# A change to a kernel

A Trainium2 kernel in raw Bass. Each change is traced through the code before it is run; then its result is given, and at the end why.

## The inputs

From the reference program:

~~~python
D_MODEL = 1024
BATCH = 1
SEQ = 512
DEPTH = 1
CTX_LEN = 256
GRID_W = 64
CHUNK = 64
EPS = 1e-6
GLA_HEADS = 4
GLA_DK = 64
GLA_DV = 128
GLA_INNER = GLA_HEADS * GLA_DV
GLA_RANK = 16
GLA_GATE_NORM = 16.0
SSD_HEADS = 8
SSD_P = 64
SSD_N = 64
SSD_GROUPS = 2
SSD_INNER = SSD_HEADS * SSD_P
SSD_CONV_DIM = SSD_INNER + 2 * SSD_GROUPS * SSD_N
CONV_K = 3
D_MIX = GLA_INNER + SSD_INNER
D_FF = -(-8 * D_MODEL // (3 * 256)) * 256
PROJ_SIZES = (GLA_HEADS * GLA_DK, GLA_HEADS * GLA_DK, GLA_INNER, GLA_INNER, 2 * GLA_RANK,
              SSD_INNER, SSD_CONV_DIM, 2 * SSD_HEADS)
D_IN_PROJ = sum(PROJ_SIZES)
PROJ_SPLITS = tuple(int(s) for s in np.cumsum(PROJ_SIZES)[:-1])
DEPTH_2 = 2
N_BRANCH = 4
BRANCH_WIDTH = 256
HEAD_DIM = 64
N_HEADS = BRANCH_WIDTH // HEAD_DIM
MLA_Q_RANK = 256
MLA_KV_RANK = 128
MLA_NOPE_DIM = 64
MLA_ROPE_DIM = 32
MLA_V_DIM = BRANCH_WIDTH // N_HEADS
ROPE_BASE = 10000.0
CONV_CH = BRANCH_WIDTH
CONV_WIDTH = 31
FORGET_BIAS_INIT = 3.0
TOP_K = 2
def setup_inputs(seed=0):
    out = dict(first_inputs(seed))
    for name, value in second_inputs(seed + 1).items():
        if name != "x":
            out[name + "_2"] = value
    return out
def setup_inputs(seed=0):
    import zlib
    import numpy as np
    out = dict(_drawn_inputs(seed))
    spreads = {}
    factors = {'conv_b': 4.02,
     'gla_bg_f': 2.769,
     'gla_bg_b': 2.969,
     'b_gate_2': 8.0,
     'b_forget_2': 56.232,
     'mla_q_norm_2': 8.0,
     'mla_kv_norm_2': 8.0,
     'conv_b_2': 6.546,
     'conv_ln_g_2': 7.291,
     'conv_ln_b_2': 8.0,
     'b_router_group_2': 4.623,
     'b_router_expert_2': 6.121}
    for name, (base, spread) in spreads.items():
        noise = np.random.default_rng([zlib.crc32(name.encode()), seed]).standard_normal(out[name].shape)
        drawn = base * np.exp(spread * noise) if base else spread * noise
        out[name] = jnp.asarray(drawn.astype(out[name].dtype))
    for name, factor in factors.items():
        out[name] = (out[name] * factor).astype(out[name].dtype)
    return out
~~~

## The kernel

This version passes the check below. Parts that the changes do not touch are left out, as marked.

~~~python
from contextlib import ExitStack, contextmanager
import numpy as np
import concourse.bass as bass
from concourse import mybir
F32 = mybir.dt.float32
F32R = mybir.dt.float32r
I32 = mybir.dt.int32
U32 = mybir.dt.uint32
ALU = mybir.AluOpType
ACT = mybir.ActivationFunctionType
AX = mybir.AxisListType
P = 128
D = 1024
KD = D // P
LAT, CTX = 512, 256
LT, CT = LAT // P, CTX // P
NT = LT + CT
HB = 512
# ... lines 19 to 29 left out
LAYERS = 2
# ... lines 31 to 37 left out
NE, EF = 32, 256
GROUPS, PER_GROUP = 4, 8
CAP = 80
OVER = (2 * LAT - 1) // CAP
XBLK = NE + OVER
MORE = (LAT - 1) // CAP
NEG = -1.0e30
# ... lines 45 to 53 left out
def build(nc, t):
    with ExitStack() as ctx:
# ... lines 56 to 61 left out
        def S(name):
            table = ring_sems if name in RING else layer_sems if inside["now"] else block_sems
            if name not in table:
                spare = [s for n, s in block_sems.items() if n not in taken] if table is layer_sems else []
                if spare:
                    n = next(n for n in block_sems if n not in taken)
                    taken.add(n)
                    table[name] = block_sems[n]
                else:
                    table[name] = ctx.enter_context(nc.semaphore(name if table is not layer_sems else "layer_" + name))
            return table[name]
# ... lines 73 to 83 left out
        ps = ctx.enter_context(nc.psum_tensor("banks", [P, 8, HB], F32))
        x_res = sb("x_res", [P, LT, D])
# ... lines 86 to 93 left out
        ident_r = sb("ident", [P, P], F32R)
        ident = ident_r[:, :].bitcast(F32)
        u_le = sb("u_le", [P, P])
        u_ge = sb("u_ge", [P, P])
        u_lt = sb("u_lt", [P, P])
        n_gt = sb("n_gt", [P, P])
        ones = sb("ones", [P, P])
# ... lines 101 to 107 left out
        stat = sb("stat", [P, 64])
# ... lines 109 to 128 left out
        def mm(out, pairs):
            pairs = list(pairs)
            for i, (l, r) in enumerate(pairs):
                last = nc.tensor.matmul(out, l, r, start=(i == 0), stop=(i == len(pairs) - 1))
            return last
# ... lines 134 to 189 left out
        def A(at, *shape):
            return cut(at, *shape)[0]
        def A_r(at, *shape):
            return cut(at, *shape, of=arena_r)[0]
# ... lines 194 to 277 left out
        def consts_pool(pool):
            g = nc.gpsimd
            ident, causal = A(24000, P), A(24128, P)
# ... lines 281 to 440 left out
        def turn_pe(pe, name, src, tiles, need, bank0=0, nk=KD, nb=TURN_BANKS):
# ... lines 442 to 453 left out
        def turn_act(act, name, tiles, write, bank0=0, nk=KD):
# ... lines 455 to 469 left out
        def modulated(chunk):
            def write(k, t0, w, src):
                r = 48 if t0 >= LT else 0
                return nc.scalar.activation(hT[:, k, t0 * P:t0 * P + w], src, ACT.Identity,
                                            scale=cols[:, r + 8 * (chunk + 1) + k:r + 8 * (chunk + 1) + k + 1],
                                            bias=cols[:, r + 8 * chunk + k:r + 8 * chunk + k + 1])
# ... lines 476 to 481 left out
        tok_of = lambda i: slice(i * P, (i + 1) * P)
# ... lines 483 to 1049 left out
        def post_tile(dve, name, y, i_post, i):
# ... lines 1051 to 1057 left out
            V.tensor_tensor(x_res[:, i, :], x_res[:, i, :], y[:, i, :], ALU.add).then_inc(S(name + "_x"), 1)
        def out_act(act):
# ... lines 1060 to 1067 left out
            for i in range(LT):
# ... lines 1069 to 1077 left out
                nc.scalar.activation(stat[:, 20 + i:21 + i], stat[:, i:i + 1], ACT.Sqrt, bias=eps_a[:, :], scale=1.0 / D).then_inc(S("ffn_rms"), 1)
# ... lines 1079 to 1083 left out
        def out_dve(dve):
            V = nc.vector
            def hat(i):
# ... lines 1087 to 1089 left out
                V.tensor_scalar(xf_hat[:, i, :], x_res[:, i, :], stat[:, 24 + i:25 + i], None, ALU.mult).then_inc(S("ffn_hat"), 1)
            def parts(i):
                for b in range(2):
# ... lines 1093 to 1096 left out
                    V.tensor_tensor(hT_r[:, at, tok_of(i)], hT[:, at, tok_of(i)], up_x_all[:, at, tok_of(i)].bitcast(F32), ALU.subtract).then_inc(S("up_x_lo"), 1)
# ... lines 1098 to 1116 left out
        def up_pe(pe):
            pe.wait_ge(S("up_x_lo"), 2 * LT)
            for u in range(UP):
                for q in range(4):
                    pe.wait_ge(S("unit_lo"), 4 * u + q + 1)
                    for f in range(2):
# ... lines 1123 to 1125 left out
                        for m in range(2):
                            c0 = 256 * m + P * f
# ... lines 1128 to 1225 left out
        ln_row = A(4096, 2, D)
# ... lines 1227 to 1250 left out
        sb_mask = A_r(17980, P)
# ... lines 1252 to 1256 left out
        f_row = A_r(17468, LAT)
        f_pick = A_r(4608, H2, P)
        fox_p = A(16384, 2, LAT)
        fox_pt = [A(6144, LT, LAT), A(8192, LT, LAT)]
        px_hi = [A_r(1024 + LAT * k, LAT) for k in range(4)] + [A_r(19516 + LAT * k, LAT) for k in range(4)]
        px_lo = [A_r(3072 + LAT * k, LAT) for k in range(2)] + [A_r(20540 + LAT * k, LAT) for k in range(2, KD)]
        gx_hi = [A_r(20480 + LAT * k, LAT) for k in range(KD)]
        w_br = A(6144, 4, 2, D)
        merged = A(14336, KD, LAT)
        mg_hi = A_r(6144, KD, LAT)
        mg_lo = A_r(14336, KD, LAT)
        gate_s = A(18432, 2, LAT)
        yT_lo = A_r(0, 4, 2, LAT)
# ... lines 1270 to 1304 stand in the diff
        ove_f = A(7932, OVER)
        ove_i = A(7944, OVER).bitcast(I32)
        go_f = A(7956, 2)
        go_i = A(7958, 2).bitcast(I32)
# ... lines 1309 to 1322 stand in the diff
        xt_lo = hT_all_r[:, 4096:4096 + 2 * KD * CAP].rearrange("p (c k n) -> p c k n", c=2, k=KD)
        ew_hi = hT_all_r[:, 0:4096].rearrange("p (h s k n) -> p h s k n", h=2, s=2, k=4)
        e_sil = hT_all[0:CAP, 5376:5376 + 2 * EF].rearrange("p (c n) -> p c n", c=2)
        e_h = A(23624, 2, EF)[0:CAP]
        ht_hi = A_r(12040, 2, 2, CAP)
        ht_lo = A_r(24136, 2, 2, CAP)
        dn_hi = A_r(0, 2, D)
        dn_hi_last = hT_all_r[:, 0:2 * D].rearrange("p (f n) -> p f n", f=2)
        yb = A(12360, 2, D)[0:CAP]
        comb = A(14408, LT, 2, D)
        e_diag = A(22600, 2 * LT, P)
        rope = sb("rope", [P, 2, LT, RD])
        iota = sb("iota", [P, CAP])
        tok_f = sb("tok_f", [P, 2 * LT])
        seen_over = sb("seen_over", [P, 1])
        past = sb("past", [P, 2, MORE])
# ... lines 1339 to 1361 left out
        def yb_open_pool(pool):
            for c in range(2):
                nc.gpsimd.dma_start(y_rows[2 * LAT:2 * LAT + 1, 0:P], ident[0:1, :]).then_inc(S(f"yb_out{c}"), 16)
# ... lines 1365 to 1372 left out
        def rope_pe(pe):
            pe.wait_ge(S("pos_float"), 1)
            nc.tensor.transpose(ps[:, 6, 0:LT], pos_f[:, :], ident[0:LT, 0:LT]).then_inc(S("pos_acc"), 1)
# ... lines 1376 to 1398 left out
        def at_layer(name, lay):
            return t[name][bass.ds(lay, 1)]
        const_rows = ((0, "mla_q_norm_2", 2), (2, "mla_kv_norm_2", 1), (3, "b_gate_2", 32), (97, "conv_b_2", 2),
                      (99, "conv_ln_g_2", 2), (101, "conv_ln_b_2", 2))
        def layer_const_act(act, lay, j):
            if j < len(const_rows):
                r, name, n = const_rows[j]
                act.dma_start(rows_tmp[r:r + n, :], at_layer(name, lay).rearrange("a (k p) -> (a k) p", p=P)).then_inc(S("rows_in"), 16)
            elif j == len(const_rows):
                act.dma_start(rows_tmp[35:97, :], at_layer("conv_w_2", lay).rearrange("a w (k p) -> (a w k) p", p=P)).then_inc(S("rows_in"), 16)
            else:
                act.dma_start(f_bias[:, :], at_layer("b_forget_2", lay).broadcast_to([P, H2])).then_inc(S("rows_in"), 16)
# ... lines 1411 to 1421 left out
        def mla_pe(pe, R):
            def z0_tile(i):
                if i >= 2:
                    pe.wait_ge(S("z0_hat"), i - 1)
                mm(ps[:, 4 + i % 2, 0:420], [(hT[:, k, tok_of(i)], slot(N_Z0)[:, k, 0:420]) for k in range(KD)]).then_inc(S("z0_acc"), 1)
# ... lines 1427 to 1433 left out
            def uq_tile(i):
# ... lines 1435 to 1437 left out
                mm(ps[:, 2, 0:384], [(cq_t[:, k, tok_of(i)], slot(N_UQ)[:, k, 0:384]) for k in range(2)]).then_inc(S("uq_acc"), 1)
                mm(ps[:, 3, :], [(ckv_t[:, tok_of(i)], slot(N_UQ)[:, 2, :])]).then_inc(S("uq_acc"), 1)
# ... lines 1440 to 1456 left out
            nc.tensor.transpose(ps[:, 7, 0:103], rows_tmp[0:103, :], ident[0:103, 0:103]).then_inc(S("c2_acc"), 1)
# ... lines 1458 to 1475 left out
        def mla_act(act, lay):
            A_ = nc.scalar.activation
            def z0_root(i):
# ... lines 1479 to 1484 left out
                A_(stat[:, 8 + 2 * i:10 + 2 * i], stat[:, 2 * i:2 * i + 2], ACT.Sqrt, bias=eps_b[:, :]).then_inc(S("z0_rms"), 1)
# ... lines 1486 to 1500 left out
            def q_turned(i):
                act.wait_ge(S("mqk_acc"), 2 * i + 1)
                A_(mq_t[0:MD, :, tok_of(i)], ps[0:MD, 6, :].rearrange("p (h n) -> p h n", n=P), ACT.Copy).then_inc(S("mqk_qfree"), 1)
# ... lines 1504 to 1610 left out
        def soft_pe(pe, nm, q, k, v, p, pt, row=None):
# ... lines 1612 to 1812 left out
        def conv_mean_pe(pe):
            pe.wait_ge(S("f_row_out"), 2)
            mm(ps[:, SMALL_BANK, :], [(ones[:, :], c_acc[:, k, :]) for k in range(2)]).then_inc(S("cv_mean"), 1)
        def conv_var_pe(pe):
            pe.wait_ge(S("cv_sq"), 1)
            mm(ps[:, SMALL_BANK, :], [(ones[:, :], c_sq[:, k, :]) for k in range(2)]).then_inc(S("cv_var"), 1)
# ... lines 1819 to 1825 left out
        def conv_root_act(act):
# ... lines 1827 to 1829 left out
            nc.scalar.activation(c_rs, c_rs, ACT.Exp, scale=-0.5).then_inc(S("cv_std"), 1)
        def conv_hat_dve(dve):
            dve.wait_ge(S("cv_std"), 1)
            nc.vector.tensor_tensor(c_acc, c_acc, c_rs[:, None, :].to_broadcast([P, 2, LAT]), ALU.mult).then_inc(S("glu_hat"), 1)
        def conv_silu_act(act):
            act.wait_ge(S("glu_hat"), 1)
            for k in range(2):
                nc.scalar.activation(yT[:, 2, k, :], c_acc[:, k, :], ACT.Silu, scale=c2[:, 99 + k:100 + k],
                                     bias=c2[:, 101 + k:102 + k])
# ... lines 1839 to 1846 left out
        def fsum_dve(dve):
            dve.wait_ge(S("f_row_out"), 1)
            nc.vector.scalar_tensor_tensor(f_row[F_LOW:F_ROWS, :], ps[0:H2, SMALL_BANK, :], -1.0, f_row[0:H2, :].bitcast(F32), ALU.mult, ALU.subtract).then_inc(S("f_row_out"), 1)
# ... lines 1850 to 1857 left out
        def sb_pe(pe):
            def logits(s):
                r, k, q0 = sb_step(s)
                if s >= 2:
                    pe.wait_ge(S("sb_own"), s - 1)
                for e in range(2):
                    bank = ps[:, sb_bank(s) + e, :]
                    nc.tensor.matmul(bank[:, q0:LAT], s_k[:, r, tok_of(k)], s_q[:, 2 * r + e, q0:LAT], start=True, stop=False)
                    last = nc.tensor.matmul(bank[:, q0:q0 + P], ident_r[:, :], sb_mask, start=False, stop=True)
                last.then_inc(S("sb_z"), 1)
# ... lines 1868 to 1908 left out
        def sb_act(act):
            A_ = nc.scalar.activation
            nc.scalar.preload_act_table_set(EXP_LN)
            for s in range(SB_STEPS + 1):
                if s < SB_STEPS:
# ... lines 1914 to 1922 left out
                    A_(tt, tt, ACT.Ln, bias=one_c[:, :]).then_inc(S("sb_ln"), 1)
                if s:
# ... lines 1925 to 1927 left out
                    A_(a, a, ACT.Exp).then_inc(S("sb_exp"), 1)
# ... lines 1929 to 1937 left out
        def sb_dve(dve):
            V = nc.vector
            for s in range(SB_STEPS):
# ... lines 1941 to 1948 left out
                V.scalar_tensor_tensor(a, sb_z(s, q0), 0.0, sb_t[:, s % 2, :, q0:LAT], ALU.min, ALU.subtract).then_inc(S("sb_own"), 1)
# ... lines 1950 to 1965 left out
        def gate_sp(sp, lay, R):
            w = at_layer("w_in_2", lay).rearrange("a (k p) n -> p (a k) n", p=P)
            for j in range(8):
                n, c0 = N_GT + j, 2468 + j * HB
                load(sp, n, R, [(slot(n)[:, 0:4, :], w[:, 0:4, c0:c0 + HB]), (slot(n)[:, 4:8, :], w[:, 4:8, c0:c0 + HB])])
            wo = at_layer("w_o_2", lay).rearrange("a (k p) n -> p (a k) n", p=P)
            for j in range(2):
                n, c0 = N_WO + j, j * HB
                load(sp, n, R, [(slot(n)[:, 0:4, :], wo[:, 0:4, c0:c0 + HB]), (slot(n)[:, 4:8, :], wo[:, 4:8, c0:c0 + HB])])
        def gate_pe(pe, R):
            for j in range(8):
                br, half = divmod(j, 2)
                n = N_GT + j
                for q in range(4):
# ... lines 1980 to 1982 left out
                    for d in range(4):
# ... lines 1984 to 1989 left out
                        if q == 3:
                            if d == 0:
                                pe.wait_ge(S("br_lo"), branch_at(j) + 1)
                            c0 = half * HB + d * P
                            mm3(ps[:, 4 + d, :], [(wb_hi[:, k, d * P:(d + 1) * P], w_br_lo[:, br, k, c0:c0 + P], yb_hi[:, k, :], yT_lo[:, br, k, :])
# ... lines 1995 to 2000 left out
            for q in range(4):
                pe.wait_ge(S("mg_lo"), 2 * q + 2)
                pe.wait_ge(S("unit_lo"), U_GT + 32 + q + 1)
                for i in range(LT):
                    last = mm3(ps[:, i, :], [(mg_hi[:, k, tok_of(i)], mg_lo[:, k, tok_of(i)], hi_cols(q, e, 0, HB), slot_lo(N_WO)[:, k, :])
                                             for e, k in enumerate((2 * q, 2 * q + 1))], q == 0, q == 3)
                    if q == 3:
# ... lines 2008 to 2014 stand in the diff
                if i == 0:
                    pe.wait_ge(S("unit_lo"), U_GT + 36 + q + 1)
# ... lines 2017 to 2022 stand in the diff
        U_GT = 4 * len(pj_jobs)
        def gate_run(c, split, merged_part, branch_parts):
            if c:
                split(c, 1)
# ... lines 2027 to 2042 left out
        def gate_act(act, lay, R):
# ... lines 2044 to 2048 left out
            for br in range(4):
                act.dma_start(w_br[:, br, :, :], at_layer("w_branch_2", lay)[:, br, :, :].rearrange("a (k p) n -> p (a k) n", p=P)).then_inc(S("wbr_in"), 16)
# ... lines 2051 to 2061 left out
            for j in range(8):
# ... lines 2063 to 2065 left out
                for d in range(4):
# ... lines 2067 to 2071 left out
                    nc.scalar.activation(gate_s[:, g % 2, :], ps[:, d, :], ACT.Sigmoid, bias=c2[:, col:col + 1]).then_inc(S("gt_sig"), 1)
# ... lines 2073 to 2080 left out
        def gate_dve(dve):
# ... lines 2082 to 2090 left out
            def branch_parts(j):
                if j % 2 == 0:
                    dve.wait_ge(S("br_hi"), branch_at(j))
                    V.tensor_tensor(yT_lo[:, j // 2, :, :], yT[:, j // 2, :, :], yb_hi.bitcast(F32), ALU.subtract).then_inc(S("br_lo"), 1)
                dve.wait_ge(S("br_hi"), branch_at(j) + 1)
                V.tensor_tensor(wb_cols(w_br_lo, j), wb_cols(w_br, j), wb_hi.bitcast(F32), ALU.subtract).then_inc(S("br_lo"), 1)
# ... lines 2097 to 2111 left out
            for q in range(4):
                dve.wait_ge(S("unit_hi"), U_GT + 36 + q + 1)
                V.tensor_tensor(wo_unit(ring_r, q), wo_unit(ring, q), wo_hi[:, q, :, :].bitcast(F32), ALU.subtract).then_inc(S("unit_lo"), 1)
# ... lines 2115 to 2120 left out
        def wo_tile_dve(dve, i):
            dve.wait_ge(S("wo_acc"), LT + i + 1)
            x = x_res[:, i, HB:D]
            nc.vector.scalar_tensor_tensor(x, x, ALPHA, ps[:, 4 + i % 2, :], ALU.mult, ALU.add).then_inc(S("wo_free"), 1)
            dve.drain()
            ln_stats(dve, "ln1", i, (1,))
        def ln_load(act, lay, which):
            act.dma_start(ln_row[:, 0, :], at_layer(which + "_g_2", lay).broadcast_to([P, D])).then_inc(S(which + "_in"), 16)
            act.dma_start(ln_row[:, 1, :], at_layer(which + "_b_2", lay).broadcast_to([P, D])).then_inc(S(which + "_in"), 16)
        def ln2_act(act):
            def turned(i):
                act.dma_start(t["out"][0][tok_of(i), :], x_res[:, i, :]).then_inc(S("out_done"), 16)
                x_turn_act(act, "x_turn", i, 4 + 2 * (i % 2))
            for i in range(LT):
                act.wait_ge(S("ln2_var"), i + 1)
                nc.scalar.activation(stat[:, i:i + 1], mv[:, i, 1:2], ACT.Sqrt, bias=eps_b[:, :]).then_inc(S("ln2_std"), 1)
# ... lines 2137 to 2140 left out
            turned(LT - 1)
        def ln_stats(dve, which, i, halves):
            V = nc.vector
            for j in halves:
                V.bn_stats(bn[:, i, j, :], x_res[:, i, j * HB:(j + 1) * HB])
# ... lines 2146 to 2152 stand in the diff
            V.reciprocal(stat[:, 8 + i:9 + i], stat[:, i:i + 1])
            if i == 0:
# ... lines 2155 to 2353 stand in the diff
            pool.wait_ge(S("rows_out"), LT * 16)
        def ex_up(b):
            return N_EX + max(2 * b - 1, 0)
        def ex_down(b):
            return N_EX + min(2 * b + 2, 2 * NE - 1)
# ... lines 2359 to 2368 left out
        def over_blocks(eng):
            eng.wait_ge(S("over_ready"), 1)
            return eng.value_load(go_i[0:1, 0:1], min_val=0, max_val=OVER)
        def overflows(eng):
            return eng.If(over_blocks(eng) > 0)
        def experts_sp(sp, lay, R):
# ... lines 2375 to 2405 left out
            with sp.If(n_over > 0):
# ... lines 2407 to 2413 left out
                sp.wait_ge(S("ov_dn"), OVER + 1)
# ... lines 2415 to 2429 left out
        def experts_pe(pe, lay, R):
# ... lines 2431 to 2461 left out
                pe.wait_ge(S("ex_ht"), b + 1)
                pe.wait_ge(S("ex_yb"), b + 1)
                rows_out(c, ex_down(n)).then_inc(S("ex_dn"), 1)
            def first():
                turn_x(0, 0, 0)
# ... lines 2467 to 2472 stand in the diff
                down(b - 1, 1 - c, n - 1)
                turn_h(b, c)
            def last():
                b = NE - 1
                up(b, 1, b)
# ... lines 2478 to 2483 left out
            def overflow_pe():
                with overflows(pe):
                    pe.wait_ge(S("ex_yb"), NE + 1)
                    with pe.Fori(0, OVER, 1) as k:
# ... lines 2488 to 2521 left out
        def experts_act(act, lay, R):
# ... lines 2523 to 2586 left out
            with overflows(act):
# ... lines 2588 to 2603 left out
                act.wait_ge(S("ov_free"), OVER + 1)
# ... lines 2605 to 2608 left out
        def experts_dve(dve, lay):
# ... lines 2610 to 2617 left out
            def down_lo(n, hi=dn_hi):
                return V.tensor_tensor(dn_rows(ring_r, n), dn_rows(ring, n), hi.bitcast(F32), ALU.subtract)
            def hidden_lo(c):
                flat_ = lambda x: x[:, c, :, :].rearrange("p a n -> p (a n)")
                return V.tensor_tensor(flat_(ht_lo), ps[:, 6, 0:2 * CAP], flat_(ht_hi).bitcast(F32), ALU.subtract)
# ... lines 2623 to 2633 left out
                down_lo(ex_down(n)).then_inc(S("ex_dl"), 1)
            def h_lo(b, c):
                dve.wait_ge(S("ex_hh"), b + 1)
                hidden_lo(c).then_inc(S("ex_ht"), 1)
            def first():
# ... lines 2639 to 2653 stand in the diff
                mult(b, c)
                x_lo(b + 1, 1 - c)
                w_lo(b + 1, n + 1, 1)
                h_lo(b, c)
            def last():
# ... lines 2659 to 2665 left out
            with overflows(dve):
                with dve.Fori(0, OVER, 1) as k:
# ... lines 2668 to 2678 left out
        def experts_pool(pool, lay, done):
# ... lines 2680 to 2712 left out
            with overflows(pool):
                before = pool.value_load(go_i[0:1, 1:2], min_val=0, max_val=LAYERS - 1) * (16 * OVER)
# ... lines 2715 to 2717 left out
                with pool.Fori(0, OVER, 1) as k:
# ... lines 2719 to 2721 left out
                    pool.wait_ge(S("ov_in"), before + 16 * k + 16)
# ... lines 2723 to 2725 left out
                    pool.wait_ge(S("ov_out"), before + 16 * k + 16)
# ... lines 2727 to 2945 left out
~~~

## The check

Each version is built for the chip and then run in the instruction-level simulator with its race detector on. The run must end, and the outputs must be finite and agree with the reference within bounds. A version can fail by a data race, a semaphore race, a deadlock, NaN or inf, wrong values, a read of memory that it has not written, or a refusal by the build. The simulator fills memory that was never written with NaN and refuses most reads of bytes that still belong to an earlier tile.

## Change 1, to the kernel above

~~~diff
--- before.py
+++ after.py
@@ -1270,35 +1270,36 @@
         yb_hi = A_r(19456, 2, LAT)
         wb_hi = A_r(4096, 2, HB)
         w_br_lo = A_r(6144, 4, 2, D)
-        w_rt = A(10240, KD, 36)
-        b_rt = A(10528, 2)
-        lgT = A(10532, LAT)
-        lg = A(6468, LT, 36)
-        gp8 = A(11044, LT, 8)
-        over_t = A(11080, MORE, NE)
-        past_t = A(11300, 2 * LT, MORE)
+        w_rt = A(10240, KD, 40)
+        b_row = A(10560, 40)
+        lg = A(2048, LT, 40)
+        over_t = A(6468, MORE, NE)
+        past_t = A(6660, 2 * LT, MORE)
         wo_hi = A_r(20480, 4, 2, HB)
-        gmx = A(6644, LT, 8)
-        gix = A(6676, LT * 8).bitcast(U32).rearrange("p (a b) -> p a b", a=LT)
-        emx = A(6708, LT, 8)
-        eix = A(6740, LT * 8).bitcast(U32).rearrange("p (a b) -> p a b", a=LT)
+        gmx = A(2208, LT, 8)
+        gix = A(2240, LT * 8).bitcast(U32).rearrange("p (a b) -> p a b", a=LT)
+        emx = A(2272, LT, 8)
+        eix = A(2304, LT * 8).bitcast(U32).rearrange("p (a b) -> p a b", a=LT)
+        gidx = A(2336, LT)
+        g_out = A(2340, LT, 4)
+        inside_g = A(2356, LT, NE)
+        eid = A(2484, LT, 2)
+        oh = A(2492, LT, 2, NE)
+        ohs_r = A_r(2748, LT, NE)
+        rt_t = A(2876, 2 * LT, NE)
+        r_ = A(3132, 2 * LT)
+        before_r = A_r(3140, P)
+        ones_r = A_r(3268, P)
+        slot_rank = A(3396, CAP)
+        floor_c = A(3476, 1)
+        dump_c = A(3477, 1)
         gex = A(6772, LT, 4)
-        gohm = A(6788, LT, 4)
-        gsel = A(6804, LT, 4, 8)
-        ing = A(6932, LT, 8)
         grp_p = A(6964, LT)
-        gidx = A(6968, LT)
         e_w = A(6972, 2, LT)
-        eid = A(6980, 2, LT)
-        oh = A(6988, 2, LT, NE)
-        ohs = A(7244, LT, NE)
-        rank = A(7372, LT, NE)
         cnt = A(7500, NE)
         over_n = A(7532, NE)
         over_end = A(7564, NE)
         over_at = A(7596, NE)
-        rt_t = A(7628, 2 * LT, NE)
-        r_ = A(7884, 2 * LT)
         o_ = A(7892, 2 * LT)
         q_ = A(7900, 2 * LT)
         b_ = A(7908, 2 * LT)
@@ -1309,14 +1310,14 @@
         ove_t = A(7960, OVER, NE)
         tok_tab = A(8344, XBLK).bitcast(I32)[0:CAP, :]
         row_tab = A(11720, XBLK).bitcast(I32)[0:CAP, :]
-        tab_f = A(11764, XBLK)[0:CAP, :]
-        tab_t = A(11808, XBLK)[0:CAP, :]
+        tok_f32 = A(11764, XBLK)[0:CAP, :]
+        row_f32 = A(11808, XBLK)[0:CAP, :]
+        row_fix = A(11854, XBLK)[0:CAP, :]
         tok_cur = [A(8388, 1).bitcast(I32)[0:CAP, :], A(8389, 1).bitcast(I32)[0:CAP, :]]
-        tab_0 = A(11854, XBLK)[0:1, :]
         row_cur = [A(11852, 1).bitcast(I32)[0:CAP, :], A(11853, 1).bitcast(I32)[0:CAP, :]]
-        pl_oh = A(18432, 2 * LT, CAP)
-        bl_oh = A(19072, 2 * LT, XBLK)
-        slot_rank = A(19424, CAP)
+        pl_oh = A_r(18432, 2 * LT, CAP)
+        bl_oh = A_r(19072, 2 * LT, 2, NE)
+        bl_over = A_r(19584, 2 * LT, 2, OVER)
         xg = A(8392, 2, D)[0:CAP]
         hT_all, hT_all_r = (m[:, :, :].rearrange("p k n -> p (k n)") for m in (hT, hT_r))
         xt_hi = A_r(10440, 2, KD, CAP)
@@ -2008,7 +2009,7 @@
                         last.then_inc(S("wo_acc"), 1)
                 if q < 3:
                     last.then_inc(S("unit_used"), 1)
-        def wo_tile_pe(pe, i):
+        def wo_tile_pe(pe, i, between=None):
             if i >= 2:
                 pe.wait_ge(S("wo_free"), i - 1)
             for q in range(4):
@@ -2017,6 +2018,8 @@
                 last = mm3(ps[:, 4 + i % 2, :], [(mg_hi[:, k, tok_of(i)], mg_lo[:, k, tok_of(i)], wo_hi[:, q, e, :], slot_lo(N_WO + 1)[:, k, :])
                                                  for e, k in enumerate((2 * q, 2 * q + 1))], q == 0, q == 3,
                            ("chunk_free",) if i + q == 0 else ())
+                if q == 1 and between:
+                    between()
             last.then_inc(S("wo_acc"), 1)
             if i == LT - 1:
                 pe.drain().then_inc(S("chunk_free"), 1)
@@ -2146,7 +2149,7 @@
             if halves[-1] == 1:
                 dve.drain()
                 V.bn_aggr(mv[:, i, :], bn[:, i, :, :]).then_inc(S(which + "_var"), 1)
-        def ln_tile(dve, which, i):
+        def ln_tile(dve, which, i, parts=1):
             V = nc.vector
             x = x_res[:, i, :]
             dve.wait_ge(S(which + "_std"), i + 1)
@@ -2155,199 +2158,224 @@
                 dve.wait_ge(S(which + "_in"), 32)
             V.scalar_tensor_tensor(x, x, mv[:, i, 0:1], ln_row[:, 0, :], ALU.subtract, ALU.mult)
             dve.drain()
-            V.scalar_tensor_tensor(x, x, stat[:, 8 + i:9 + i], ln_row[:, 1, :], ALU.mult, ALU.add).then_inc(S(which + "_rows"), 1)
+            for a in range(parts):
+                c = slice(a * D // parts, (a + 1) * D // parts)
+                V.scalar_tensor_tensor(x[:, c], x[:, c], stat[:, 8 + i:9 + i], ln_row[:, 1, c], ALU.mult, ALU.add).then_inc(S(which + "_rows"), 1)
         def route_load(act, lay):
             act.dma_start(w_rt[:, :, 0:4], at_layer("w_router_group_2", lay).rearrange("a (k p) n -> p (a k) n", p=P)).then_inc(S("wrt_in"), 16)
-            act.dma_start(w_rt[:, :, 4:36], at_layer("w_router_expert_2", lay).rearrange("a (k p) n -> p (a k) n", p=P)).then_inc(S("wrt_in"), 16)
-            act.dma_start(b_rt[0:4, 0:1], at_layer("b_router_group_2", lay).rearrange("a n -> n a")).then_inc(S("wrt_in"), 16)
-            act.dma_start(b_rt[4:36, 0:1], at_layer("b_router_expert_2", lay).rearrange("a n -> n a")).then_inc(S("wrt_in"), 16)
+            act.dma_start(w_rt[:, :, 8:40], at_layer("w_router_expert_2", lay).rearrange("a (k p) n -> p (a k) n", p=P)).then_inc(S("wrt_in"), 16)
+            act.dma_start(b_row[:, 0:4], at_layer("b_router_group_2", lay).broadcast_to([P, GROUPS])).then_inc(S("wrt_in"), 16)
+            act.dma_start(b_row[:, 8:40], at_layer("b_router_expert_2", lay).broadcast_to([P, NE])).then_inc(S("wrt_in"), 16)
         def route_act(act, lay):
             A_ = nc.scalar.activation
-            def shifted(i):
-                act.wait_ge(S("lg_tok"), i + 1)
-                A_(lgT[0:36, tok_of(i)], ps[0:36, 6 + i % 2, 0:P], ACT.Identity, bias=b_rt[0:36, 0:1]).then_inc(S("lg_bias"), 1)
-            act.wait_ge(S("wrt_in"), 4 * 16)
             for i in range(LT):
                 act.wait_ge(S("ln1_var"), i + 1)
                 A_(stat[:, i:i + 1], mv[:, i, 1:2], ACT.Sqrt, bias=eps_b[:, :]).then_inc(S("ln1_std"), 1)
-                act.wait_ge(S("ln1_rows"), i + 1)
+                for h in range(2):
+                    act.wait_ge(S("m_turned"), 2 * i + h + 1)
+                    A_(hT[:, 4 * h:4 * h + 4, tok_of(i)], ps[:, 2 * (i % 2) + h, :].rearrange("p (k n) -> p k n", n=P), ACT.Copy).then_inc(S("m_copied"), 1)
+                act.wait_ge(S("ln1_rows"), 2 * i + 2)
                 act.dma_start(x_rows[i * P:(i + 1) * P, :], x_res[:, i, :]).then_inc(S("rows_out"), 16)
-                act.wait_ge(S("m_turned"), i + 1)
-                A_(hT[:, :, tok_of(i)], ps[:, 2 * (i % 2):2 * (i % 2) + 2, :].rearrange("p a (b n) -> p (a b) n", n=P), ACT.Copy).then_inc(S("m_copied"), 1)
-                if i:
-                    shifted(i - 1)
-            shifted(LT - 1)
             ln_load(act, lay, "ln2")
             act.wait_ge(S("lg_shift"), 1)
-            A_(gex, gex, ACT.Exp).then_inc(S("lg_exp"), 1)
-            act.wait_ge(S("e_diff"), 1)
-            A_(e_w[:, 1, :], e_w[:, 1, :], ACT.Exp).then_inc(S("e_exp"), 1)
+            A_(gex, gex, ACT.Exp)
+            A_(e_w[:, 1, :], e_w[:, 1, :], ACT.Exp).then_inc(S("ex_gates"), 1)
         def route_pe(pe):
             def turn_tile(i):
-                pe.wait_ge(S("ln1_rows"), i + 1)
                 pe.wait_ge(S("wo_half"), LT)
-                if i >= 2:
-                    pe.wait_ge(S("m_copied"), i - 1)
-                for k in range(KD):
-                    last = nc.tensor.transpose(ps[:, 2 * (i % 2) + k // 4, (k % 4) * P:(k % 4 + 1) * P], x_res[:, i, k * P:(k + 1) * P], ident[:, :])
-                last.then_inc(S("m_turned"), 1)
+                for h in range(2):
+                    pe.wait_ge(S("ln1_rows"), 2 * i + h + 1)
+                    if i >= 2:
+                        pe.wait_ge(S("m_copied"), 2 * i + h - 3)
+                    for k in range(4 * h, 4 * h + 4):
+                        last = nc.tensor.transpose(ps[:, 2 * (i % 2) + h, (k % 4) * P:(k % 4 + 1) * P], x_res[:, i, k * P:(k + 1) * P], ident[:, :])
+                    last.then_inc(S("m_turned"), 1)
             def logits(i):
                 if i == 0:
                     pe.wait_ge(S("wrt_in"), 4 * 16)
-                pe.wait_ge(S("m_copied"), i + 1)
-                mm(ps[0:36, 6 + i % 2, 0:P], [(w_rt[:, k, :], hT[:, k, tok_of(i)]) for k in range(KD)]).then_inc(S("lg_tok"), 1)
-            def back(i):
-                pe.wait_ge(S("lg_bias"), i + 1)
-                return nc.tensor.transpose(ps[:, 4, 64 * i:64 * i + 36], lgT[0:36, tok_of(i)], ident[0:36, 0:36])
+                    pe.wait_ge(S("wrt_zero"), 1)
+                if i >= 2:
+                    pe.wait_ge(S("lg_read"), i - 1)
+                for k in range(KD):
+                    if k % 4 == 0:
+                        pe.wait_ge(S("m_copied"), 2 * i + k // 4 + 1)
+                    last = nc.tensor.matmul(ps[:, 6 + i % 2, 0:40], hT[:, k, tok_of(i)], w_rt[:, k, :], start=(k == 0), stop=(k == KD - 1))
+                last.then_inc(S("lg_acc"), 1)
             for i in range(LT):
-                wo_tile_pe(pe, i)
+                wo_tile_pe(pe, i, (lambda: logits(i - 2)) if i >= 2 else None)
                 if i:
                     turn_tile(i - 1)
-                if i >= 2:
-                    logits(i - 2)
             logits(LT - 2)
-            pe.wait_ge(S("wo_free"), LT - 1)
-            back(0)
-            back(1)
             turn_tile(LT - 1)
-            back(2)
             logits(LT - 1)
-            back(LT - 1).then_inc(S("lg_acc"), 1)
-            pe.wait_ge(S("chosen"), 1)
-            def count(c0, c1, before, tiles, start=False, stop=False):
-                return nc.tensor.matmul(ps[:, 3, c0:c1], before[:, :], ohs[:, tiles, :].rearrange("p t n -> p (t n)"), start=start, stop=stop)
-            for m in range(LT):
-                count(NE * (m + 1), NE * (LT + 1), ones, slice(0, LT - m), start=(m == 0))
-            count(NE, NE * LT, u_lt, slice(1, LT))
-            count(0, NE, u_lt, slice(0, 1), stop=True).then_inc(S("rank_acc"), 1)
+            def count(c0, c1, which, tiles, start=False, stop=False):
+                return nc.tensor.matmul(ps[:, 5, c0:c1], which, tiles, start=start, stop=stop)
+            pe.wait_ge(S("wo_free"), LT)
+            pe.wait_ge(S("chosen"), 2)
+            for s in range(LT - 1):
+                count(NE * (s + 1), NE * (LT + 1), ones_r, ohs_r[:, s:s + 1, :].to_broadcast([P, LT - s, NE]), start=(s == 0))
+            count(0, NE * (LT - 1), before_r, ohs_r[:, 0:LT - 1, :])
+            pe.wait_ge(S("chosen"), 3)
+            count(NE * LT, NE * (LT + 1), ones_r, ohs_r[:, LT - 1, :])
+            count(NE * (LT - 1), NE * LT, before_r, ohs_r[:, LT - 1, :], stop=True).then_inc(S("rank_acc"), 1)
             pe.wait_ge(S("placed"), 1)
-            mm(ps[0:CAP, 6, 0:XBLK], [(pl_oh[:, j, :], bl_oh[:, j, :]) for j in range(2 * LT)]).then_inc(S("tab_acc"), 1)
+            for j in range(2 * LT):
+                last = nc.tensor.matmul(ps[0:CAP, 4, 0:2 * NE], pl_oh[:, j, :], bl_oh[:, j, :, :].rearrange("p a n -> p (a n)"),
+                                        start=(j == 0), stop=(j == 2 * LT - 1))
+            last.then_inc(S("tab_acc"), 1)
+        def token_of(a, b, n):
+            return tok_f[:, None, a:b].to_broadcast([P, 2, b - a]).rearrange("p j t -> p t j")[:, :, :, None].to_broadcast([P, b - a, 2, n])
+        def row_of(a, b, n):
+            return tok_f[:, :].rearrange("p (j t) -> p t j", j=2)[:, a:b, :][:, :, :, None].to_broadcast([P, b - a, 2, n])
+        def by_tile(v):
+            return v.rearrange("p (t j) -> p t j", t=LT)
+        def chosen_dve(dve, a, b):
+            V = nc.vector
+            dr = dve.drain
+            for i in range(a, b):
+                dve.wait_ge(S("lg_acc"), i + 1)
+                V.tensor_tensor(lg[:, i, :], ps[:, 6 + i % 2, 0:40], b_row, ALU.add).then_inc(S("lg_read"), 1)
+            dr()
+            for i in range(a, b):
+                V.max(gmx[:, i, :], lg[:, i, 0:8])
+            dr()
+            for i in range(a, b):
+                V.max_index(gix[:, i, :], gmx[:, i, :], lg[:, i, 0:8])
+            dr()
+            V.tensor_copy(gidx[:, a:b], gix[:, a:b, 0])
+            dr()
+            V.tensor_tensor(g_out[:, a:b, :], iota[:, None, 0:GROUPS].to_broadcast([P, b - a, GROUPS]), gidx[:, a:b, None].to_broadcast([P, b - a, GROUPS]), ALU.not_equal)
+            dr()
+            for i in range(a, b):
+                V.scalar_tensor_tensor(inside_g[:, i, :].rearrange("p (g e) -> p g e", g=GROUPS), g_out[:, i, :, None].to_broadcast([P, GROUPS, PER_GROUP]), NEG,
+                                       lg[:, i, 8:40].rearrange("p (g e) -> p g e", g=GROUPS), ALU.mult, ALU.add)
+            dr()
+            for i in range(a, b):
+                V.max(emx[:, i, :], inside_g[:, i, :])
+            dr()
+            for i in range(a, b):
+                V.max_index(eix[:, i, :], emx[:, i, :], inside_g[:, i, :])
+            dr()
+            V.tensor_copy(eid[:, a:b, :], eix[:, a:b, 0:2])
+            dr()
+            V.tensor_tensor(oh[:, a:b, :, :], iota[:, None, None, 0:NE].to_broadcast([P, b - a, 2, NE]), eid[:, a:b, :][:, :, :, None].to_broadcast([P, b - a, 2, NE]), ALU.is_equal)
+            dr()
+            V.tensor_tensor(ohs_r[:, a:b, :], oh[:, a:b, 0, :], oh[:, a:b, 1, :], ALU.add).then_inc(S("chosen"), 1)
+            bl = bl_oh[:, 2 * a:2 * b, :, :].rearrange("p (t j) c n -> p t j c n", j=2)
+            V.tensor_tensor(bl[:, :, :, 0, :], oh[:, a:b, :, :], token_of(a, b, NE), ALU.mult)
+            V.tensor_tensor(bl[:, :, :, 1, :], oh[:, a:b, :, :], row_of(a, b, NE), ALU.mult)
+        def tables(dve, tok, row, c0, c1):
+            V = nc.vector
+            V.tensor_scalar(tok_f32[:, c0:c1], tok, -1.0, floor_c[0:CAP, :], ALU.add, ALU.max)
+            dve.drain()
+            V.tensor_copy(tok_tab[:, c0:c1], tok_f32[:, c0:c1])
+            dve.drain().then_inc(S("tabbed" if c0 == 0 else "ov_tabbed"), 1)
+            V.tensor_scalar(row_f32[:, c0:c1], row, -1.0, None, ALU.add)
+            dve.drain()
+            V.tensor_scalar(row_fix[:, c0:c1], row_f32[:, c0:c1], 0.0, dump_c[0:CAP, :], ALU.is_lt, ALU.mult)
+            dve.drain()
+            V.tensor_tensor(row_f32[:, c0:c1], row_f32[:, c0:c1], row_fix[:, c0:c1], ALU.add)
+            dve.drain()
+            V.tensor_copy(row_tab[:, c0:c1], row_f32[:, c0:c1])
         def route_dve(dve):
             V = nc.vector
             dr = dve.drain
-            V.memset(gp8, NEG)
+            V.memset(w_rt[:, :, 4:8], 0.0)
+            V.memset(b_row[:, 4:8], NEG)
+            V.tensor_scalar(floor_c, tok_f[:, 0:1], 1.5, -1.0, ALU.is_lt, ALU.add)
+            V.tensor_scalar(dump_c, tok_f[:, 0:1], 1.5, 2.0 * LAT + 1.0, ALU.is_lt, ALU.mult)
+            V.tensor_copy(before_r, u_lt[:, :])
+            V.tensor_copy(ones_r, ones[:, :])
+            dr().then_inc(S("wrt_zero"), 1)
             wo_tile_dve(dve, 0)
             for i in range(1, LT):
-                ln_tile(dve, "ln1", i - 1)
+                ln_tile(dve, "ln1", i - 1, 2)
+                if i == LT - 1:
+                    dve.wait_ge(S("wrt_in"), 4 * 16)
+                    chosen_dve(dve, 0, 1)
                 wo_tile_dve(dve, i)
-            ln_tile(dve, "ln1", LT - 1)
-            dr()
-            dve.wait_ge(S("lg_acc"), 1)
-            lg_ps = ps[:, 4, 0:256].rearrange("p (t n) -> p t n", t=LT)
-            V.tensor_copy(gp8[:, :, 0:4], lg_ps[:, :, 0:4])
-            V.tensor_copy(lg, lg_ps[:, :, 0:36])
-            dr()
-            for i in range(LT):
-                V.max(gmx[:, i, :], gp8[:, i, :])
-            dr()
-            for i in range(LT):
-                V.max_index(gix[:, i, :], gmx[:, i, :], gp8[:, i, :])
-            V.tensor_tensor(gex, lg[:, :, 0:4], gmx[:, :, 0:1].to_broadcast([P, LT, 4]), ALU.subtract).then_inc(S("lg_shift"), 1)
-            dve.wait_ge(S("lg_exp"), 1)
-            V.tensor_reduce(grp_p, gex, AX.X, ALU.add)
-            dr()
-            V.tensor_copy(gidx, gix[:, :, 0])
-            V.reciprocal(grp_p, grp_p)
-            dr()
-            V.tensor_tensor(gohm, iota[:, None, 0:4].to_broadcast([P, LT, 4]), gidx[:, :, None].to_broadcast([P, LT, 4]), ALU.is_equal)
-            dr()
-            V.tensor_tensor(gsel, lg[:, :, 4:36].rearrange("p t (g e) -> p t g e", g=GROUPS),
-                            gohm[:, :, :, None].to_broadcast([P, LT, GROUPS, PER_GROUP]), ALU.mult)
-            dr()
-            V.tensor_reduce(ing, gsel.rearrange("p t g e -> p t e g"), AX.X, ALU.add)
-            dr()
-            for i in range(LT):
-                V.max(emx[:, i, :], ing[:, i, :])
-            dr()
-            for i in range(LT):
-                V.max_index(eix[:, i, :], emx[:, i, :], ing[:, i, :])
-            V.tensor_tensor(e_w[:, 1, :], emx[:, :, 1], emx[:, :, 0], ALU.subtract).then_inc(S("e_diff"), 1)
-            dve.wait_ge(S("e_exp"), 1)
-            V.tensor_scalar(e_w[:, 0, :], e_w[:, 1, :], 1.0, None, ALU.add)
-            for j in range(2):
-                V.tensor_copy(eid[:, j, :], eix[:, :, j])
-            dr()
-            V.reciprocal(e_w[:, 0, :], e_w[:, 0, :])
-            for j in range(2):
-                V.scalar_tensor_tensor(eid[:, j, :], gidx, float(PER_GROUP), eid[:, j, :], ALU.mult, ALU.add)
-            dr()
-            V.tensor_tensor(e_w[:, 0, :], e_w[:, 0, :], grp_p, ALU.mult)
-            for j in range(2):
-                V.tensor_tensor(oh[:, j, :, :], iota[:, None, 0:NE].to_broadcast([P, LT, NE]), eid[:, j, :][:, :, None].to_broadcast([P, LT, NE]), ALU.is_equal)
-            dr()
-            V.tensor_tensor(e_w[:, 1, :], e_w[:, 1, :], e_w[:, 0, :], ALU.mult)
-            V.tensor_tensor(ohs, oh[:, 0, :, :], oh[:, 1, :, :], ALU.add)
-            dr().then_inc(S("chosen"), 1)
+            ln_tile(dve, "ln1", LT - 1, 2)
+            chosen_dve(dve, 1, LT - 1)
+            dve.wait_ge(S("slots_in"), 1)
+            chosen_dve(dve, LT - 1, LT)
+            V.tensor_tensor(gex, lg[:, :, 0:4], gmx[:, :, 0:1].to_broadcast([P, LT, 4]), ALU.subtract)
+            V.tensor_tensor(e_w[:, 1, :], emx[:, :, 1], emx[:, :, 0], ALU.subtract)
+            dr().then_inc(S("lg_shift"), 1)
             dve.wait_ge(S("rank_acc"), 1)
-            V.tensor_copy(rank, ps[:, 3, 0:128].rearrange("p (t n) -> p t n", t=LT))
-            V.tensor_copy(cnt, ps[:, 3, 128:160])
-            dr()
-            V.tensor_tensor(over_t, cnt[:, None, :].to_broadcast([P, MORE, NE]), past[:, 0, :][:, :, None].to_broadcast([P, MORE, NE]), ALU.is_gt)
-            dr()
-            V.tensor_reduce(over_n, over_t.rearrange("p m e -> p e m"), AX.X, ALU.add)
-            dr()
-            V.tensor_tensor_scan(over_end, ones[:, 0:NE], over_n, 0.0, ALU.mult, ALU.add)
-            dr()
-            V.tensor_tensor(over_at, over_end, over_n, ALU.subtract)
-            ohf = oh.rearrange("p j t e -> p j (t e)")
-            tf = rt_t.rearrange("p (j t) e -> p j (t e)", j=2)
-            V.tensor_tensor(tf, ohf, rank.rearrange("p t e -> p (t e)")[:, None, :].to_broadcast([P, 2, LT * NE]), ALU.mult)
+            V.tensor_tensor(rt_t.rearrange("p (t j) e -> p t j e", j=2), oh,
+                            ps[:, 5, 0:NE * LT].rearrange("p (t n) -> p t n", t=LT)[:, :, None, :].to_broadcast([P, LT, 2, NE]), ALU.mult)
             dr()
             V.tensor_reduce(r_, rt_t, AX.X, ALU.add)
             dr()
-            V.tensor_tensor(rt_t, oh.rearrange("p j t e -> p (j t) e"), over_at[:, None, :].to_broadcast([P, 2 * LT, NE]), ALU.mult)
+            V.tensor_tensor(pl_oh, slot_rank[:, None, :].to_broadcast([P, 2 * LT, CAP]), r_[:, :, None].to_broadcast([P, 2 * LT, CAP]), ALU.is_equal)
+            dr().then_inc(S("placed"), 1)
+            V.tensor_copy(cnt, ps[:, 5, NE * LT:NE * (LT + 1)])
+            dve.wait_ge(S("tab_acc"), 1)
+            tables(dve, ps[0:CAP, 4, 0:NE], ps[0:CAP, 4, NE:2 * NE], 0, NE)
+        def gates_dve(dve):
+            V = nc.vector
+            dr = dve.drain
+            dve.wait_ge(S("ex_gates"), 1)
+            V.tensor_reduce(grp_p, gex, AX.X, ALU.add)
+            V.tensor_scalar(e_w[:, 0, :], e_w[:, 1, :], 1.0, None, ALU.add)
+            dr()
+            V.tensor_tensor(e_w[:, 0, :], e_w[:, 0, :], grp_p, ALU.mult)
+            dr()
+            V.reciprocal(e_w[:, 0, :], e_w[:, 0, :])
+            dr()
+            V.tensor_tensor(e_w[:, 1, :], e_w[:, 1, :], e_w[:, 0, :], ALU.mult)
+            dr()
+        def over_dve(dve):
+            V = nc.vector
+            dr = dve.drain
+            V.tensor_tensor(over_t, cnt[:, None, :].to_broadcast([P, MORE, NE]), past[:, 0, :][:, :, None].to_broadcast([P, MORE, NE]), ALU.is_gt)
+            V.tensor_tensor(past_t, r_[:, :, None].to_broadcast([P, 2 * LT, MORE]), past[:, 1, :][:, None, :].to_broadcast([P, 2 * LT, MORE]), ALU.is_gt)
+            dr()
+            V.tensor_reduce(over_n, over_t.rearrange("p m e -> p e m"), AX.X, ALU.add)
+            V.tensor_reduce(q_, past_t, AX.X, ALU.add)
+            dr()
+            V.tensor_tensor_scan(over_end, ones[:, 0:NE], over_n, 0.0, ALU.mult, ALU.add)
+            V.tensor_scalar(b_, q_, 0.5, None, ALU.is_gt)
+            V.scalar_tensor_tensor(r_, q_, -float(CAP), r_, ALU.mult, ALU.add)
+            dr()
+            V.tensor_tensor(over_at, over_end, over_n, ALU.subtract)
+            V.tensor_tensor(ove_t, over_end[:, None, :].to_broadcast([P, OVER, NE]), iota[:, 0:OVER][:, :, None].to_broadcast([P, OVER, NE]), ALU.is_le)
+            V.tensor_tensor(pl_oh, slot_rank[:, None, :].to_broadcast([P, 2 * LT, CAP]), r_[:, :, None].to_broadcast([P, 2 * LT, CAP]), ALU.is_equal)
+            dr()
+            V.tensor_tensor(rt_t, oh.rearrange("p t j e -> p (t j) e"), over_at[:, None, :].to_broadcast([P, 2 * LT, NE]), ALU.mult)
+            V.tensor_reduce(ove_f, ove_t, AX.X, ALU.add)
             dr()
             V.tensor_reduce(o_, rt_t, AX.X, ALU.add)
-            V.tensor_tensor(past_t, r_[:, :, None].to_broadcast([P, 2 * LT, MORE]), past[:, 1, :][:, None, :].to_broadcast([P, 2 * LT, MORE]), ALU.is_gt)
-            dr()
-            ef = eid.rearrange("p j t -> p (j t)")
-            V.tensor_reduce(q_, past_t, AX.X, ALU.add)
-            V.tensor_scalar(o_, o_, float(NE - 1), None, ALU.add)
-            dr()
-            V.tensor_scalar(b_, q_, 0.5, None, ALU.is_gt)
-            V.tensor_tensor(o_, o_, q_, ALU.add)
-            V.scalar_tensor_tensor(r_, q_, -float(CAP), r_, ALU.mult, ALU.add)
-            dr()
-            V.tensor_tensor(o_, o_, ef, ALU.subtract)
-            dr()
-            V.tensor_tensor(o_, o_, b_, ALU.mult)
-            dr()
-            V.tensor_tensor(b_, o_, ef, ALU.add)
-            dr()
-            V.tensor_tensor(bl_oh, iota[:, None, 0:XBLK].to_broadcast([P, 2 * LT, XBLK]), b_[:, :, None].to_broadcast([P, 2 * LT, XBLK]), ALU.is_equal)
-            dve.wait_ge(S("slots_in"), 1)
-            V.tensor_tensor(pl_oh, slot_rank[:, None, :].to_broadcast([P, 2 * LT, CAP]), r_[:, :, None].to_broadcast([P, 2 * LT, CAP]), ALU.is_equal)
-            dr()
-            V.tensor_tensor(bl_oh, bl_oh, tok_f[:, :, None].to_broadcast([P, 2 * LT, XBLK]), ALU.mult)
-            dr().then_inc(S("placed"), 1)
-            V.tensor_tensor(ove_t, over_end[:, None, :].to_broadcast([P, OVER, NE]), iota[:, 0:OVER][:, :, None].to_broadcast([P, OVER, NE]), ALU.is_le)
-            dr()
-            V.tensor_reduce(ove_f, ove_t, AX.X, ALU.add)
-            dr()
             V.tensor_scalar(ove_f, ove_f, float(NE - 1), None, ALU.min)
             dr()
+            V.tensor_tensor(o_, o_, q_, ALU.add)
             V.tensor_copy(ove_i, ove_f)
             V.tensor_copy(go_f[:, 0:1], over_end[:, NE - 1:NE])
             V.tensor_copy(go_f[:, 1:2], seen_over[:, :])
             dr()
+            V.tensor_tensor(o_, o_, b_, ALU.mult)
             V.tensor_copy(go_i, go_f)
             V.scalar_tensor_tensor(seen_over[:, :], go_f[:, 0:1], 0.5, seen_over[:, :], ALU.is_gt, ALU.add)
-            dr().then_inc(S("over_ready"), 1)
-            dve.wait_ge(S("tab_acc"), 1)
-            V.tensor_scalar(tab_f, ps[0:CAP, 6, 0:XBLK], -1.0, None, ALU.add)
             dr()
-            V.tensor_scalar(tab_t, tab_f, LAT - 0.5, -float(LAT), ALU.is_gt, ALU.mult)
-            V.tensor_scalar(tab_0, tab_f[0:1, :], 0.0, 2.0 * LAT + 1.0, ALU.is_lt, ALU.mult)
+            V.tensor_tensor(rt_t[:, :, 0:OVER], iota[:, None, 1:OVER + 1].to_broadcast([P, 2 * LT, OVER]), o_[:, :, None].to_broadcast([P, 2 * LT, OVER]), ALU.is_equal)
             dr()
-            V.tensor_tensor(tab_t, tab_t, tab_f, ALU.add)
-            dr()
-            V.tensor_scalar(tab_t[0:1, :], tab_t[0:1, :], 0.0, None, ALU.max)
-            V.tensor_tensor(tab_f[0:1, :], tab_f[0:1, :], tab_0, ALU.add)
-            dr()
-            V.tensor_copy(tok_tab, tab_t)
-            V.tensor_copy(row_tab, tab_f)
+            hit = rt_t[:, :, 0:OVER].rearrange("p (t j) n -> p t j n", j=2)
+            bl = bl_over.rearrange("p (t j) c n -> p t j c n", j=2)
+            V.tensor_tensor(bl[:, :, :, 0, :], hit, token_of(0, LT, OVER), ALU.mult)
+            V.tensor_tensor(bl[:, :, :, 1, :], hit, row_of(0, LT, OVER), ALU.mult)
+            dr().then_inc(S("ov_placed"), 1)
+        def over_pe(pe):
+            pe.wait_ge(S("ov_placed"), 1)
+            for j in range(2 * LT):
+                last = nc.tensor.matmul(ps[0:CAP, 7, 0:2 * OVER], pl_oh[:, j, :], bl_over[:, j, :, :].rearrange("p a n -> p (a n)"),
+                                        start=(j == 0), stop=(j == 2 * LT - 1))
+            last.then_inc(S("ov_tab"), 1)
+        def over_tables_dve(dve):
+            dve.wait_ge(S("ov_tab"), 1)
+            tables(dve, ps[0:CAP, 7, 0:OVER], ps[0:CAP, 7, OVER:2 * OVER], NE, XBLK)
+            dve.drain().then_inc(S("over_ready"), 1)
         def route_pool(pool):
-            pool.wait_ge(S("chosen"), 1)
+            pool.wait_ge(S("wo_free"), LT)
             nc.gpsimd.iota(slot_rank, pattern=[[1, 16], [16, CAP // 16]], base=0, channel_multiplier=0, allow_small_or_imprecise_dtypes=True).then_inc(S("slots_in"), 1)
             nc.gpsimd.memset(xg, 0.0)
             pool.drain()
@@ -2467,6 +2495,7 @@
                 up(0, 0, 0)
                 turn_x(1, 1, 0)
                 turn_h(0, 0)
+                over_pe(pe)
             def body(b, c, n, it):
                 up(b, c, n)
                 turn_x(1 - c, n + 1, it)
@@ -2639,15 +2668,18 @@
                 for h in range(2):
                     w_lo(0, 0, h)
                 x_lo(0, 0)
+                gates_dve(dve)
                 for j in range(2):
                     for i in range(LT):
                         V.tensor_scalar(e_diag[:, j * LT + i, :], ident[:, :], e_w[:, j, i:i + 1], None, ALU.mult)
                 dve.drain().then_inc(S("diag_full"), 1)
+                over_dve(dve)
                 w_lo(1, 1, 0)
                 mult(0, 0)
                 x_lo(1, 1)
                 w_lo(1, 1, 1)
                 h_lo(0, 0)
+                over_tables_dve(dve)
             def body(b, c, n, it):
                 d_lo(b - 1, n - 1)
                 w_lo(b + 1, n + 1, 0)
~~~

### Trace

1. The hunks in order.
 a. Tile map: `w_rt` grows to KD×40 at 10240, `b_row` at 10560; `lg`, `gmx`, `oh`, `ohs_r`, `rt_t`, `r_`, `before_r`, `ones_r`, `slot_rank`, `floor_c`, `dump_c` move to 2048..3478; `over_t`, `past_t` to 6468..6708.
 b. Tables: `tok_f32`, `row_f32`, `row_fix`; `pl_oh`, `bl_oh`, `bl_over` become F32R at 18432..19776.
 c. `wo_tile_pe` gets a `between` callback after q == 1.
 d. `ln_tile` gets `parts`, so `ln1_rows` counts 2 a tile.
 e. Routing on ACT, PE and DVE is rewritten: banks 6 and 7 logits, 5 counts, 4 tables, 7 overflow; semaphores `lg_read`, `lg_acc`, `chosen`, `wrt_zero`, `ex_gates`, `ov_placed`, `ov_tab`.
 f. `route_pool` now waits on `wo_free` ≥ LT instead of `chosen` ≥ 1.
 g. `over_pe` joins `first()` of the PE; `gates_dve`, `over_dve`, `over_tables_dve` join `first()` of the DVE.

2. Addresses, in fp32 elements per partition. `w_rt` is 10240..10560 (8×40), `b_row` 10560..10600. `mg_hi` = 6144..10240, `mg_lo` = 14336..18432, `yT_lo` = 0..4096, `w_br_lo` = 6144..14336, `wo_hi` = 20480..24576. `xg = A(8392, 2, D)[0:CAP]` is 8392..10440, on partitions 0..79, ending where `xt_hi = A_r(10440, ...)` begins. So `xg` covers 10240..10440, the first 200 columns of `w_rt` (k = 0..4 whole). Question for a later step: who keeps the memset of `xg` after the last read of `w_rt`?

3. Early DVE writes. `V.memset(w_rt[:, :, 4:8], 0.0)`, `before_r` and `ones_r` land in old `w_br_lo` and `yT_lo` bytes. The old code wrote `gp8` at 11044, also inside `w_br_lo`, at the same point. The DVE's share of the last branch product lies in left-out lines, so its wait cannot be quoted. The DMA columns 0:4 and 8:40 are disjoint from the memset columns, and `logits(0)` waits for `wrt_in` 64 and `wrt_zero` 1, so all 40 columns are written before use.

4. ACT, PE and DVE counts. For tile 0, `ln_tile` gives `ln1_rows` 1 and 2; `turn_tile(0)` waits 1, then 2, and gives `m_turned` 1 and 2; ACT copies give `m_copied` 1 and 2. For i = 2, `m_copied` waits are 1 and 2, which free banks 0 and 1. For i = 3 they are 3 and 4, which free banks 2 and 3. These agree.

5. Could the new interleaving deadlock? `logits(0)` is issued inside `wo_tile_pe(2)` and needs `m_copied` 2; `turn_tile(0)` is already issued after `wo_tile_pe(1)`. The DVE at i = 3 runs `ln_tile(2)`, then `chosen_dve(0, 1)` waiting `lg_acc` 1, which precedes the end of `wo_tile_pe(2)`, itself already consumed. `wo_tile_pe(3)` needs `wo_free` 2, available. `logits(2)` needs `lg_read` 1, from tile 0; `logits(3)` needs 2, given by the first add of `chosen_dve(1, 3)` before its wait for `lg_acc` 3. `slots_in` needs only `wo_free` 4, given by `wo_tile_dve(3)` before the DVE waits. No cycle appears.

6. Does the interleaved product spoil the open group of `wo_tile_pe`? For i = 2 the group is in bank 4 and `logits(0)` in bank 6; for i = 3, bank 5 and bank 7. The Trainium skill says a first-flagged matmul clears the written bits of its own bank and quadrants only, so the open sums keep theirs.

7. Counts in bank 5. s = 0 writes 32..160 (4 tiles wide) with start, s = 1 64..160, s = 2 96..160; `before_r` adds 0..96, then tile 3 adds 128..160 and 96..128. Columns 0..32 find cleared bits and are overwritten. Widths agree with NE×(LT − s). `chosen` reaches 1, 2 and 3 through the calls (0,1), (1,3), (3,4), matching waits 2 and 3. Bank 5 is free because PE waits `wo_free` 4.

8. Tables. Empty entries are 0; minus 1 gives −1, and `floor_c` is 0 on partition 0 and −1 elsewhere, so only partition 0 is lifted to 0. `dump_c` is 1025 on partition 0, so −1 becomes 1024 = 2·LAT there. Both agree with the old `tab_0` path.

9. `route_pool`. Old line: `pool.wait_ge(S("chosen"), 1)`. The old `chosen` followed the DVE's wait on `lg_acc`, hence every logits product had finished reading `w_rt`. New line: `pool.wait_ge(S("wo_free"), LT)`, followed by the iota and `nc.gpsimd.memset(xg, 0.0)`. `wo_free` is incremented once per tile, in `wo_tile_dve`; the PE's `pe.wait_ge(S("wo_free"), i - 1)` agrees. Its fourth increment follows the fourth tile's `wo_acc`, so `mg_hi` reads up to 10240 are done.

10. What remains to be read in 10240..10440 at that moment? PE order after `wo_tile_pe(3)` (which contained `logits(1)`): `turn_tile(2)`, `logits(2)`, `turn_tile(3)`, `logits(3)`. Every logits call reads `w_rt[:, k, :]` for k = 0..7. `logits(3)` waits for `m_copied` 7 and 8, which need ACT copies after `turn_tile(3)`, which needs `ln1_rows` 7 and 8 from `ln_tile("ln1", 3, 2)`. That DVE work comes after the DVE has issued the increment of `wo_free` to 4, and also after ACT's square root. So the pool is released before `logits(3)` can start.

11. Does anything else order the pool behind `logits(3)`? The printed pool lines up to the memset have only the `wo_free` wait; the iota writes `slot_rank` at 3396 and carries `slots_in`, an output signal. The `pool.drain()` stands after the memset. PE waits on nothing that the pool produces before `logits(3)`. The memset is therefore unordered with the reads of k = 0..4 by `logits(2)` and `logits(3)`. The Trainium skill's overview says that engines run in parallel unless a semaphore stands between them, and that unsynchronised access to the same memory is a hazard.

12. Partition overlap: the memset covers partitions 0..79 and the product reads all 128, so real bytes are shared. The zeros would also drop contributions to the last tiles' logits; that wrong choice of experts follows from the same race.

13. Remaining places. `bl_oh` at 19072..19584 is written for tile 0 while tile 3's output product runs; that product reads `mg_hi`, `mg_lo` and `wo_hi`, none of which overlaps. `gex` at 6772 lies in `mg_hi` but is written after `lg_acc` 4. `over_t` and `past_t` are written later still. `pl_oh` is rewritten in `over_dve` after the DVE passed `tab_acc`, so the first table product is done.

14. Weighing: the semaphore counts and table arithmetic close, while `memset(xg)` against `logits(3)` on `w_rt` has no ordering on any schedule. The forecast is a data race in SBUF between the Pool memset and the PE's read of the router weights, ahead of any wrong value it causes.

Verdict before the run: it fails with a data race (chance of passing: 4 in 100).

### Result

The version failed with a data race.

~~~text
RaceCondition: Single-core race (core 0)
READ(arena) without proper synchronization with prior op WRITE(arena) which is Pool instruction #64, but this READ is only synchronized with Pool instructions through #62.
Prior Instruction I-16925 :  PL Memset out=[dt.float32@arena_set+8392:[[25000, 80], [1, 2048]]] mode=Const constant=0 
Current Instruction I-6469 :  PE Matmult wait:S[mix_acc]>=5 out=[dt.float32@banks_set+3072:[[4096, 128], [1, 40]]] in=[dt.float32@arena_set+10240:[[25000, 128], [1, 40]], dt.float32@hT_set+256:[[6144, 128], [1, 128]]] start_tensor_calc=True stop_tensor_calc=False tile_size=(128, 128) tile_position=(0, 0) 
~~~

## Why change 1 failed

Another version passed the same check. Against the failing version:

~~~diff
--- before.py
+++ after.py
@@ -1270,8 +1270,8 @@
         yb_hi = A_r(19456, 2, LAT)
         wb_hi = A_r(4096, 2, HB)
         w_br_lo = A_r(6144, 4, 2, D)
-        w_rt = A(10240, KD, 40)
-        b_row = A(10560, 40)
+        w_rt = A(3480, KD, 40)
+        b_row = A(3800, 40)
         lg = A(2048, LT, 40)
         over_t = A(6468, MORE, NE)
         past_t = A(6660, 2 * LT, MORE)
@@ -2214,7 +2214,8 @@
             pe.wait_ge(S("chosen"), 2)
             for s in range(LT - 1):
                 count(NE * (s + 1), NE * (LT + 1), ones_r, ohs_r[:, s:s + 1, :].to_broadcast([P, LT - s, NE]), start=(s == 0))
-            count(0, NE * (LT - 1), before_r, ohs_r[:, 0:LT - 1, :])
+            count(0, NE, before_r, ohs_r[:, 0, :])
+            count(NE, NE * (LT - 1), before_r, ohs_r[:, 1:LT - 1, :])
             pe.wait_ge(S("chosen"), 3)
             count(NE * LT, NE * (LT + 1), ones_r, ohs_r[:, LT - 1, :])
             count(NE * (LT - 1), NE * LT, before_r, ohs_r[:, LT - 1, :], stop=True).then_inc(S("rank_acc"), 1)
~~~

The message names a Pool `Memset` at arena 8392, 80 partitions by 2048 elements, and a `Matmult` reading 10240. The memset is `nc.gpsimd.memset(xg, 0.0)`: `xg` covers 8392..10440 on partitions 0..79. `w_rt = A(10240, KD, 40)` covers 10240..10560, so 200 elements (k = 0..4) are shared. The matmul writes element 3072 of the banks, which is bank 6, and takes `hT` at 256, which is `tok_of(2)` with k = 0; it waits for 5. That is the first product of `logits(2)`, with `m_copied` ≥ 5.

The change replaced `pool.wait_ge(S("chosen"), 1)` by `pool.wait_ge(S("wo_free"), LT)`. The passing kernel had the same overlap, but its `chosen` followed the DVE's wait on `lg_acc`, and so every read of `w_rt`. `wo_free` reaches 4 from `wo_tile_dve(dve, 3)`, whose own wait is on `wo_acc` and before which the DVE has waited only for `lg_acc` 1 among the logits; `logits(2)` and `logits(3)` come after `wo_tile_pe(3)`, ordered with Pool by nothing.

The repair's `w_rt = A(3480, KD, 40)` and `b_row = A(3800, 40)` end at 3840, outside `xg`: a cure. Its second hunk splits the `before_r` count at column `NE`, so that no one matmul covers both columns 0..32, whose bits are still clear, and columns 32..96, already written; that concerns bank 5 alone and plays no part in this race. A chip could be harmed too: the Trainium skill's architecture page says engines run in parallel and unsynchronised access to one memory is a real hazard; zeroed router weights would give wrong logits (not run).

The trace in hindsight. Steps 9 to 11 decided it: step 9 set the old `chosen` wait against `wo_free`, step 10 placed `logits(2)` and `logits(3)` after `wo_tile_pe(3)` and `logits(3)` after the release, and step 11 found no other order. Recounted: `xg` 8392 + 2048 = 10440, 200 shared columns, `wo_free` 4, `m_copied` waits 5 and 6 for `logits(2)`, 7 and 8 for `logits(3)`. Step 14 names `logits(3)`; the message reports the earlier `logits(2)`, which step 11 also names. Step 3 left the DVE's share of the last branch product open because its lines are left out; the passing version clears that only for `before_r`, `ones_r`, `floor_c` and `dump_c`, and only for the simulator, since it moves the `w_rt` and `b_row` memsets elsewhere. Step 7 let one matmul overwrite columns 0..32 and add to 32..96, which the element-wise rule of the written bits allows on the chip; the failing run reports only the race and the passing version splits that matmul, so neither run shows that the check accepts it. The trace named no separate second fault; the wrong expert choice in step 12 is a consequence of the race.

To carry over. When a wait before a memset or other reuse write is loosened to an earlier semaphore, list every buffer that overlaps the written range and check that the new semaphore still follows the last read of each, not only of the one the wait seems meant for.
